# A change to a kernel

A Trainium2 kernel in raw Bass. Each change is traced through the code before it is run; then its result is given, and at the end why.

## The inputs

From the reference program:

~~~python
D_MODEL = 1024
BATCH = 1
SEQ = 512
DEPTH = 2
MLA_HEADS = 8
QK_NOPE_DIM = 64
QK_ROPE_DIM = 32
V_HEAD_DIM = 64
Q_LORA_RANK = 384
KV_LORA_RANK = 256
ROPE_THETA = 10000.0
Q_BLOCK = 128
MLA_WIDTH = MLA_HEADS * V_HEAD_DIM
POOL_WINDOWS = (2, 4, 8, 16)
POOL_GROUP_DIM = 64
POOL_WIDTH = len(POOL_WINDOWS) * POOL_GROUP_DIM
SG_HEADS = 4
SG_HEAD_DIM = 64
SG_WIDTH = SG_HEADS * SG_HEAD_DIM
SG_CHUNK = 128
D_MIX = MLA_WIDTH + POOL_WIDTH + SG_WIDTH
IN_COLS = Q_LORA_RANK + KV_LORA_RANK + QK_ROPE_DIM + POOL_WIDTH + 2 * SG_WIDTH
D_FF = -(-(8 * D_MODEL) // (3 * 256)) * 256
EPS = 1e-6
GRID_W = 64
CTX_LEN = 256
N_EVEN = (DEPTH + 1) // 2
N_ODD = DEPTH // 2
H_A = 4
DK_A = 128
DV_A = 128
H_B = 4
DK_B = 64
DV_B = 128
CONV_W = 3
CHUNK = 32
MIX_W = H_A * DV_A + H_B * DV_B
N_HEADS_C = 8
N_KV_C = 2
GROUP_C = N_HEADS_C // N_KV_C
HEAD_DIM = 128
AXIS_DIM = HEAD_DIM // 2
D_QKV_C = (N_HEADS_C + 2 * N_KV_C) * HEAD_DIM
D_FF_2 = ((8 * D_MODEL // 3 + 255) // 256) * 256
def setup_inputs(seed=0):
    out = dict(first_inputs(seed))
    for name, value in second_inputs(seed + 1).items():
        if name != "x":
            out[name + "_2"] = value
    return out
def setup_inputs(seed=0):
    import zlib
    import numpy as np
    out = dict(_drawn_inputs(seed))
    spreads = {}
    factors = {'q_norm': 8.0,
     'kv_norm': 6.834,
     'norm_g_2': 2.742,
     'hgrn_lb_2': 4.798,
     'ab_out_g_2': 8.0,
     'attn_qk_g_2': 8.0}
    for name, (base, spread) in spreads.items():
        noise = np.random.default_rng([zlib.crc32(name.encode()), seed]).standard_normal(out[name].shape)
        drawn = base * np.exp(spread * noise) if base else spread * noise
        out[name] = __import__('jax').numpy.asarray(drawn.astype(out[name].dtype))
    for name, factor in factors.items():
        out[name] = (out[name] * factor).astype(out[name].dtype)
    return out
~~~

## The kernel

This version passes the check below. Parts that the changes do not touch are left out, as marked.

~~~python
from contextlib import ExitStack, contextmanager
import numpy as np
import concourse.bass as bass
from concourse import mybir
F32 = mybir.dt.float32
F32R = mybir.dt.float32r
I32 = mybir.dt.int32
ALU = mybir.AluOpType
ACT = mybir.ActivationFunctionType
AX = mybir.AxisListType
P = 128
T = 512
TC = 256
D = 1024
KD = D // P
# ... lines 16 to 23 left out
FT = F // P
QUARTERS = (6, 6, 6, 4)
SLOT = 2048
# ... lines 27 to 34 left out
    def did(self, engine, *names):
        self.n[engine] = self.n.get(engine, 0) + 1
        self.also(engine, *names)
        return 1
# ... lines 39 to 42 left out
    def at(self, engine, name, i=None):
        marks, bodies = self.known
        if not marks:
            return 1
        n, loop = marks[engine, name]
        if loop is None:
            return n
        body, times = bodies[engine, loop]
        return n + (times - 1 if i is None else i) * body
# ... lines 52 to 66 left out
    def turns(self, engine, handle, name, times, done=0):
# ... lines 68 to 76 left out
    cols = {}
# ... lines 78 to 88 left out
    col = np.zeros((P, 4))
# ... lines 90 to 125 left out
    at, parts = {}, []
    for name, a in cols.items():
        a = np.ascontiguousarray(a, np.float32)
        at[name] = (sum(x.shape[1] for x in parts), a.shape[1])
        parts.append(a)
    return np.concatenate(parts, axis=1), at
def build(nc, a, out, scratch, known):
    tally = Tally(known)
    did, at, now = tally.did, tally.at, tally.now
    ctx = ExitStack()
    with ctx:
        lowest = (nc.sbuf_base + 31) // 32 * 32
        top = nc.sbuf_base + nc.sbuf_bytes_remaining
        def size(shape):
            return 4 * int(np.prod(shape[1:]))
# ... lines 141 to 144 left out
        def keep(name, shape, dtype=F32):
            t = place(name, shape, dtype, cursor[0])
            cursor[0] += (size(shape) + 31) // 32 * 32
            return t
        def lay(start, *wanted):
            made = []
            for name, shape, dtype in wanted:
                made.append(place(name, shape, dtype, start))
                start += (size(shape) + 31) // 32 * 32
            return (*made, start)
        xT = keep("xT", [P, KD, T])
        hH, hL = keep("hH", [P, KD, T], F32R), keep("hL", [P, KD, T], F32R)
        raw = [keep(f"raw{s}", [P, SLOT]) for s in range(2)]
        WH = [keep(f"WH{s}", [P, SLOT], F32R) for s in range(2)]
        WL = [keep(f"WL{s}", [P, SLOT], F32R) for s in range(2)]
        sq = keep("sq", [P, 2, T])
        ht = keep("ht", [P, 2, T])
        rstd = keep("rstd", [P, T])
        ncol, eps = keep("ncol", [P, 40]), keep("eps", [P, 1])
        ident, ones = keep("ident", [P, P]), keep("ones", [P, P])
# ... lines 165 to 168 left out
        mod, ada_b = keep("mod", [P, DEPTH, 6 * KD, 2]), keep("ada_b", [P, DEPTH, 6 * KD, 2])
        cvec = keep("cvec", [P, KD, 2])
        g_n = keep("g_n", [P, DEPTH, 4, KD])
# ... lines 172 to 177 stand in the diff
        mids, steps = keep("mids", [P, 2, T // CHUNK + 2]), keep("steps", [P, 4, TC // CHUNK])
        arena = cursor[0]
        trig, stage = lay(arena + size([P, 2, T]), ("trig", [P, T], F32))
# ... lines 181 to 217 left out
        class Latent:
            def __init__(self):
# ... lines 220 to 228 left out
                whole = part + 2 * size([P, HA, N])
                self.braw, _ = lay(last, f("braw", HA, N + 2))
# ... lines 231 to 236 stand in the diff
                self.states, logs = [], inner
                for z in range(2):
# ... lines 239 to 296 left out
        PT_ = Latent()
        PC = ContextPass()
# ... lines 299 to 301 left out
        held = {"ra": ra_wk[0:64, :], "wk": ra_wk[64:128, :], "rb": rb_em[0:64, :], "em": rb_em[64:128, :], "wi": PT_.bg[0:64, :],
                "ig": ht[0:64, 0, :], "lf": ht[0:64, 1, :], "e": sq[0:64, 0, :], "bl": sq[0:64, 1, :], "m": rstd[0:64, :]}
# ... lines 304 to 309 stand in the diff
            lasting, ("kl", [P, 2, T], F32), ("vl", [P, 4, 2 * P], F32), ("qc", [P, NH, T], F32), ("pj", [P, 4, T + TC], F32),
            ("ptj", [P, 2, T + TC], F32), ("cos2", [P, T], F32), ("sin2", [P, T], F32), ("swap2", [P, P], F32), ("jcol", [P, 4, 8], F32))
        j_y, j_tail = lay(j_end, ("j_y", [P, KD, T], F32))
        j_qH, _ = lay(j_end, ("j_qH", [P, NH, T], F32R))
        j_kH, c_kH, _ = lay(j_tail, ("j_kH", [P, 2, T], F32R), ("c_kH", [P, 2, TC], F32R))
# ... lines 315 to 320 stand in the diff
        xtok, _ = lay(lasting + 28 * 1024, ("xtok", [P, 4, D], F32))
        gdiag, _ = lay(arena, ("gdiag", [P, KD, P], F32))
        G = [ctx.enter_context(nc.psum_tensor(f"G{i}", [P, 512], F32)) for i in range(4)]
        pairs = [ctx.enter_context(nc.psum_tensor(name, [P, 1024], F32)) for name in ("SS", "MM")]
        S, M = ([pair[:, 512 * i:512 * i + 512] for i in range(2)] for pair in pairs)
        JOINT = [pair[:, T - TC:T + T] for pair in pairs]
        IN_BANKS = {"b0.n1", "b0.n2", "b1.n1", "t.n1", "t.n2", "m.n1", "m.n2"}
        def scaled_rows(n, temp, k, cols):
            return (S[1], M[0])[k % 2][:, 0:cols] if n in IN_BANKS else temp[:, k % 2, 0:cols]
# ... lines 330 to 334 left out
        def sem(name):
            return ctx.enter_context(nc.semaphore(name))
        pe_done, act_done, dve_done = sem("pe_done"), sem("act_done"), sem("dve_done")
        raw_loaded = [[sem(f"raw_loaded{b}_{part}") for part in range(2)] for b in range(2)]
        weights_hi, weights_lo = sem("weights_hi"), sem("weights_lo")
        x_loaded = [sem(f"x_loaded{t}") for t in range(4)]
        early_loaded, gains_loaded, turns_loaded, pooling_loaded = sem("early_loaded"), sem("gains_loaded"), sem("turns_loaded"), sem("pooling_loaded")
        consts_loaded, sides_loaded = sem("consts_loaded"), sem("sides_loaded")
# ... lines 343 to 348 stand in the diff
                    for q, n in enumerate(QUARTERS) for part in ("gu", "dn")]
        def columns_of(p):
            return [(f"{p}.ab", 12, SLOT), (f"{p}.ab12", 1, KD * P), (f"{p}.ab13", 4, SLOT)]
        first, size_of = {}, []
# ... lines 353 to 363 left out
        for name, n, cols in names:
            first[name] = len(size_of)
            size_of += [cols] * n
        CHUNKS = len(size_of)
# ... lines 368 to 398 left out
        passes = {"c": (0, 0, 1), "t": (1, 0, 0), "k": (2, 1, 1), "m": (3, 1, 0)}
        def shift(p, part):
            _, l, v = passes[p]
            return lambda k: mod[:, l, part * KD + k, v:v + 1]
# ... lines 403 to 411 left out
        def _(sp):
# ... lines 413 to 420 left out
            def columns(c, w, c0, cols=2 * P):
                view = slot(c, KD, cols)(raw)
                src = w[:, bass.ds(c0, cols)].rearrange("(k p) m -> p k m", p=P)
                return [(view[:, 2 * q:2 * q + 2, :], src[:, 2 * q:2 * q + 2, :]) for q in range(4)]
            def modulation(c):
                if c not in half_of:
                    return
# ... lines 428 to 434 stand in the diff
                sp.dma_start(weights[h % 2][:, :, :], rows.rearrange("(k p) m -> p k m", p=P)).then_inc(ada_loaded[h % 2], 16)
# ... lines 436 to 440 left out
            def feed_forward(n, w_g, g0, w_u, u0, w_d):
                for q, count in enumerate(QUARTERS):
                    for j in range(count):
                        t = first_tile[q] + j
                        c = first[f"{n}.gu{q}"] + j
                        view = raw[c % 2][:, :].rearrange("p (t k m) -> p t k m", t=2, k=KD)
# ... lines 447 to 454 left out
                    for c in range(first[f"{n}.dn{q}"], first[f"{n}.dn{q}"] + (4 if count == 6 else 2)):
                        cols = size_of[c] // count
                        o = (c - first[f"{n}.dn{q}"]) * cols
                        view = slot(c, count, cols)(raw)
# ... lines 459 to 563 left out
        def _(pool):
# ... lines 565 to 588 left out
            def low_parts(c0, c1):
                for c in range(c0, c1):
                    for part, cut in enumerate(parts(c)):
                        pool.wait_ge(weights_hi, 2 * c + part + 1)
                        nc.gpsimd.tensor_tensor(WL[c % 2][:, cut], raw[c % 2][:, cut], WH[c % 2][:, cut].bitcast(F32), ALU.subtract)\
                            .then_inc(weights_lo, 1)
# ... lines 595 to 614 left out
            cut2 = first["c.o"] + 2
            low_parts(cut1, cut2)
# ... lines 617 to 628 stand in the diff
        @block.scalar
        def _(act):
            def here():
                return now("act")
            hi_made = [0]
            def hi(c):
# ... lines 635 to 640 left out
                for part, cut in enumerate(parts(c)):
                    act.wait_ge(raw_loaded[c % 2][part], come(c, part))
                    nc.scalar.activation(WH[c % 2][:, cut], raw[c % 2][:, cut], ACT.Copy).then_inc(weights_hi, 1)
            def square(n, k, src, fresh):
                fresh(k)
                if k >= 2:
                    act.wait_ge(pe_done, at("pe", f"{n}.sq{k - 2}"))
                elif stats_before[0]:
                    act.wait_ge(pe_done, at("pe", stats_before[0]))
# ... lines 650 to 663 stand in the diff
                if k == 0:
                    if stats_before[0]:
                        act.wait_ge(pe_done, at("pe", stats_before[0]))
                    dst = rstd[:, 0:src.shape[-1]]
                else:
                    if k >= 3:
                        act.wait_ge(dve_done, at("dve", f"{n}.ad{k - 2}"))
                    dst = sq[:, k % 2, 0:src.shape[-1]]
                nc.scalar.activation(dst, src, ACT.Square).then_inc(act_done, did("act", f"{n}.sq{k}"))
            def stats(n, K, src, fresh, cols=T, k0=0):
                for k in range(k0, K):
# ... lines 675 to 683 stand in the diff
                        act.wait_ge(pe_done, at("pe", free)) if free else None
                    if shift:
# ... lines 686 to 691 stand in the diff
                        t = first_tile[q] + j
                        act.wait_ge(pe_done, at("pe", f"{n}.gate{t}"))
# ... lines 694 to 953 left out
            def final_square(k):
# ... lines 955 to 957 left out
                nc.scalar.activation(sq[:, k % 2, :] if k else rstd[:, :], xT[:, k, :], ACT.Square).then_inc(act_done, did("act", f"fin.sqA{k}"))
                nc.scalar.activation(gained[:, 1 + k % 2 if k else 0, :], xT[:, k, :], ACT.Square, scale=g_final[:, k:k + 1])\
# ... lines 960 to 966 stand in the diff
                h, i = divmod(q, 4)
                act.wait_ge(pe_done, at("pe", f"m.pv{q}"))
                nc.scalar.activation(hH[:, h, i * P:i * P + P], G[2 * (q % 2) + 1][:, TC:TC + P], ACT.Copy).then_inc(act_done, did("act", f"m.oH{q}"))
# ... lines 970 to 1249 left out
            def projected(n, y, N, K, after=()):
                c = first[f"{n}.o"]
                for k in range(K):
                    act.wait_ge(pe_done, at("pe", f"{n}.o{k}"))
# ... lines 1254 to 1259 stand in the diff
                        if at_k == k:
                            then()
            def ended(n, y, N, which):
                if which == 1:
                    stats(f"{n}.y1", KD, None, None, N, k0=KD)
                else:
# ... lines 1266 to 1288 stand in the diff
            projected("c", PC.y, TC, KD, ((3, final_roots), (5, lambda: turned_context(2))))
            rounded("t.n1", KD, hH, f"c.o{KD - 1}", T, shift("t", 0), late=first["t.ab"] + 1)
            turned_context(3)
            act.dma_start(scratch[0], xT[:, :, :].rearrange("p k t -> p (k t)")).then_inc(x_out, 16)
# ... lines 1293 to 1371 left out
        def _(dve):
            V = nc.vector
            def here():
                return now("dve")
            def mean(n, cols=T):
                added_sums(n, cols)
                roots(n, cols)
                dve.wait_ge(pe_done, at("pe", f"{n}.bc"))
# ... lines 1380 to 1383 left out
            def added_sum(n, k, cols=T):
                if k:
                    dve.wait_ge(act_done, at("act", f"{n}.sq{k}"))
                    if k > 1:
                        dve.wait_ge(dve_done, at("dve", f"{n}.ad{k - 1}"))
                    V.tensor_tensor(rstd[:, 0:cols], rstd[:, 0:cols], sq[:, k % 2, 0:cols], ALU.add).then_inc(dve_done, did("dve", f"{n}.ad{k}"))
            def roots(n, cols=T):
# ... lines 1391 to 1397 stand in the diff
            def norming(n, K, src, gain, H, L, cols=T, shift=None, temp=ht):
                def rest(k):
                    dve.wait_ge(act_done, at("act", f"{n}.H{k}"))
                    if shift:
                        V.scalar_tensor_tensor(L[:, k, 0:cols], scaled_rows(n, temp, k, cols), shift(k), H[:, k, 0:cols].bitcast(F32), ALU.add, ALU.subtract)\
                            .then_inc(dve_done, did("dve", f"{n}.L{k}"))
                    else:
                        V.tensor_tensor(L[:, k, 0:cols], scaled_rows(n, temp, k, cols), H[:, k, 0:cols].bitcast(F32), ALU.subtract)\
                            .then_inc(dve_done, did("dve", f"{n}.L{k}"))
# ... lines 1407 to 1673 left out
            def gain(p, r):
                return lambda k: mcols[:, passes[p][0], r, k:k + 1]
# ... lines 1676 to 1928 left out
                def rest(k):
                    dve.wait_ge(act_done, at("act", f"c.m.H{k}"))
                    own(V.tensor_tensor(hL[:, k, 0:N], ht[:, k % 2, 0:N], hH[:, k, 0:N].bitcast(F32), ALU.subtract), f"m.L{k}")
# ... lines 1932 to 1953 left out
            def final_add(k):
# ... lines 1955 to 1957 left out
                V.tensor_tensor(rstd[:, :], rstd[:, :], sq[:, k % 2, :], ALU.add).then_inc(dve_done, did("dve", f"fin.adA{k}"))
# ... lines 1959 to 1962 left out
            roots("fin")
            dve.wait_ge(dve_done, here())
# ... lines 1965 to 1970 stand in the diff
            for k in range(KD):
                V.scalar_tensor_tensor(xT[:, k, :], xT[:, k, :], g_final[:, k:k + 1], M[0][:, :], ALU.mult, ALU.mult)\
                    .then_inc(dve_done, did("dve", f"fin.{k}"))
            def added(n, which, y, x, g, N):
                mean(f"{n}.y{which}", N)
                add_to(n, which, y, x, g, N)
            def add_to(n, which, y, x, g, N, k0=0, k1=KD, temp=ht, bank=M[1]):
                for k in range(k0, k1):
# ... lines 1979 to 1983 left out
                    if k == 0 and (n, which) in back:
# ... lines 1985 to 1995 stand in the diff
                    roots("m.y2")
                    for t in range(4):
                        for half in range(2):
                            dve.wait_ge(pe_done, at("pe", f"out.{t}{half}"))
                            dve.wait_ge(dve_done, here())
                            o = xtok[:, t, half * 512:half * 512 + 512]
                            V.scalar_tensor_tensor(o, OUT[t][half][:, :], ncol[:, t:t + 1], o, ALU.mult, ALU.add).then_inc(dve_done, did("dve", f"out.{t}{half}"))
                else:
                    added(n, 2, ps.y2, x, gain(p, 3), N)
# ... lines 2005 to 2340 left out
            dve.wait_ge(pe_done, at("pe", "t.n1.bc"))
            dve.wait_ge(act_done, at("act", "ctx.5"))
            normed("t.n1", KD, lambda k: xT[:, k, :], gain("t", 0), hH, hL, T, shift("t", 0))
            latent_columns()
            recurrence = latent_recurrence()
# ... lines 2346 to 2353 stand in the diff
            dve.wait_ge(axial_loaded, 16 * 3)
# ... lines 2355 to 2392 left out
            for s in range(4 * NH + 4):
# ... lines 2394 to 2401 left out
                if s < 4 * NH:
                    dve.wait_ge(pe_done, at("pe", f"m.sc{s}"))
                    dve.wait_ge(dve_done, here())
                    col = jcol[:, s % 4, :]
# ... lines 2406 to 2408 left out
                if 1 <= s <= 4 * NH:
                    q = s - 1
                    col = jcol[:, q % 4, :]
                    dve.wait_ge(act_done, at("act", f"m.exp{q}"))
                    V.reciprocal(col[:, 7:8], col[:, 4:5]).then_inc(dve_done, did("dve", f"m.rs_{q}"))
                    if 6 <= s < 10:
# ... lines 2415 to 2426 stand in the diff
            def three(dst, K, left, right):
                for k in range(K):
                    (lh, ll), (rh, rl) = left(k), right(k)
                    for j, (x, y) in enumerate(((lh, rh), (lh, rl), (ll, rh))):
                        last = mm(dst, x, y, start=(k == 0 and j == 0), stop=(k == K - 1 and j == 2))
                return last
            def streamed(c, groups, joint=False):
# ... lines 2434 to 2440 left out
                for i, (dst, K, view, X, mark) in enumerate(groups):
                    for k in range(K):
# ... lines 2443 to 2449 stand in the diff
                    for i, (dst, left, right, mark) in enumerate(groups):
                        (lh, ll), (rh, rl) = left(k), right(k)
                        for j, (x, y) in enumerate(((lh, rh), (lh, rl), (ll, rh))):
# ... lines 2453 to 2458 stand in the diff
                if n == "t.m" and k == HEAD_ORDER[1]:
                    turned_head(HA - 1)
                pe.wait_ge(act_done, at("act", f"{n}.H{k}"))
                pe.wait_ge(dve_done, at("dve", f"{n}.L{k}"))
            def weights_of(c, view):
                return lambda k: (view(WH[c % 2], k), view(WL[c % 2], k))
            def features(H, L, cols=T):
                return lambda k: (H[:, k, 0:cols], L[:, k, 0:cols])
            def chunk(c):
                pe.wait_ge(weights_lo, 2 * c + 2)
            stats_before = [None]
            AWAKE = {"b0.n1", "b0.n2", "b1.n1", "t.y1", "t.n2", "t.y2", "m.n1", "m.y1", "m.n2", "m.y2"}
            def keep_busy(n, times):
                if n in AWAKE:
                    if n == "t.n1":
                        pe.wait_ge(act_done, at("act", "ctx.7"))
                    for _ in range(times):
                        mm(S[0][:, 0:P], ident[:, :], ident[:, :], start=True, stop=True)
# ... lines 2477 to 2485 left out
            def added_columns(n, K, cols=T):
                pe.wait_ge(dve_done, at("dve", f"{n}.ad{K - 2}"))
                for t in range(cols // P):
                    mm(M[0][:, t:t + 1], rstd[:, t * P:t * P + P], ones[:, 0:1], start=(t == 0), stop=False)
                pe.wait_ge(act_done, at("act", f"{n}.sq{K - 1}"))
# ... lines 2491 to 2497 stand in the diff
            def row_columns(n):
                pe.wait_ge(act_done, at("act", f"{n}.row"))
                for t in range(T // P):
# ... lines 2501 to 2510 stand in the diff
                if stats_before[0]:
                    pe.wait_ge(dve_done, at("dve", stats_before[0]))
                if n in ADDED:
                    added_columns(n, K, cols)
# ... lines 2515 to 2527 stand in the diff
                stats_before[0] = f"{n}.rec"
            def spread_roots(n, cols=T):
                keep_busy(n, 2)
                pe.wait_ge(dve_done, at("dve", f"{n}.rec"))
                to_all(M[1][:, 0:cols], 0).then_inc(pe_done, did("pe", f"{n}.bc"))
            def to_all(dst, col):
                for t in range(dst.shape[-1] // P):
                    last = mm(dst[:, t * P:t * P + P], ncol[:, col + t:col + t + 1].broadcast_to([P, P]), ident[:, :], start=True, stop=True)
                return last
            def stats(n, K, cols=T):
                feature_sums(n, K, cols)
                spread_roots(n, cols)
            def blocks(cols):
                return lambda b: (lambda w, k: w[:, 0:KD * cols].rearrange("p (k m) -> p k m", k=KD)[:, k, b * P:b * P + P])
# ... lines 2542 to 2545 left out
            def sums(p):
# ... lines 2547 to 2558 left out
            def feed_forward(n, N=T, FH=FH, FL=FL, freed=(), between=iter(())):
# ... lines 2560 to 2566 left out
                for q, count in enumerate(QUARTERS):
                    for j in range(count):
# ... lines 2569 to 2571 left out
                        free_banks()
                        if t == 0:
                            chunk(c)
                            opening(f"{n}.n2", KD, [(dst, weights_of(c, view), X, mark) for dst, _, view, _, mark in groups])
                        else:
                            streamed(c, groups)
                        tally.also("pe", f"used.{c}")
                        freed.append((("act", f"{n}.silu{t}"), ("dve", f"{n}.hf{t}")))
                        sums_after(c)
                        next(between, None)
                    cols = size_of[first[f"{n}.dn{q}"]] // count
                    for k in range(0, KD, 2):
# ... lines 2584 to 2586 left out
                        b0 = (2 * (FT % 2) + k) % 4 if count == 4 else k % 4
# ... lines 2588 to 3205 left out
            def key_values():
# ... lines 3207 to 3234 left out
                pe.wait_ge(dve_done, at("dve", stats_before[0]))
                for t in range(4):
                    last = mm(M[0][:, t:t + 1], sq[:, 0, t * P:t * P + P], ones[:, 0:1], start=True, stop=True)
                last.then_inc(pe_done, did("pe", "k.nk.sum"))
                stats_before[0] = "k.nk.rec"
# ... lines 3240 to 3245 stand in the diff
                    chunk(c)
                    opening(f"{n}.m", KD, [(out_bank(n, b)[:, 0:N], weights_of(c, blocks(2 * P)(b)), features(hH, hL, N), f"{n}.o{b}") for b in range(2)])
                    tally.also("pe", f"used.{c}")
                for k in range(2, KD):
                    c = first[f"{n}.o"] + k // 2
                    if k % 2 == 0:
                        chunk(c)
                    if n == "t" and k == 2:
# ... lines 3254 to 3260 stand in the diff
                        if at_k == k:
# ... lines 3262 to 3269 stand in the diff
            def context_again(half):
                pe.wait_ge(ctx_loaded, 32)
# ... lines 3272 to 3438 left out
    table, at = tables()
# ... lines 3440 to 3453 left out
~~~

## The check

Each version is built for the chip and then run in the instruction-level simulator with its race detector on. The run must end, and the outputs must be finite and agree with the reference within bounds. A version can fail by a data race, a semaphore race, a deadlock, NaN or inf, wrong values, a read of memory that it has not written, or a refusal by the build. The simulator fills memory that was never written with NaN and refuses most reads of bytes that still belong to an earlier tile. The race detector takes semaphore waits and drains, with what follows from them, as order. Queue order serves between TensorE's matmuls and transposes, except in the row-tile case below; on another engine it does not order a compute instruction's write after an earlier compute instruction's read, whatever the distance. It also counts as data races, when nothing orders them, two engines on one PSUM bank and 32-partition quadrant, reads included; two matmuls from different row tiles of one tiling mode into one bank and quadrant; and two Pool instructions in which different Q7 cores both read or both write the same 16 partitions, the cores being counted from each operand's start partition. A wait on an engine's compute instruction covers its earlier compute instructions. Most reads of SBUF or PSUM bytes last written under another tensor's name are refused, padding included.

## Change 1, to the kernel above

~~~diff
--- before.py
+++ after.py
@@ -172,6 +172,7 @@
         mcols = keep("mcols", [P, 4, 4, KD])
         lbe, lbs, lb, lb1 = keep("lbe", [P, 2, 3, HA]), keep("lbs", [P, 2, HA]), keep("lb", [P, 2, HA]), keep("lb1", [P, 2, HA])
         lbn = keep("lbn", [P, 2, HA])
+        squared_x = keep("squared_x", [P, 2, 4])
         conv, g_ab, g_qk, gate_b = keep("conv", [P, 3, 4]), keep("g_ab", [P, KD]), keep("g_qk", [P, 2]), keep("gate_b", [16, 1])
         mlast = keep("mlast", [64, 1])
         dec = keep("dec", [P, 2, 4])
@@ -231,6 +232,7 @@
                 self.ways, _ = lay(whole, f("both", 2, N // P, P))
                 self.y, _ = lay(whole, f("y", KD, N))
                 self.last, self.part = last, part
+                self.five_at = last - size([P, 5, N])
                 row = size([P, N])
                 self.both = [lay(part + k * row, fr(x, N))[0] for k, x in ((0, "rb_both"), (1, "wi_both"))]
                 inner = h_region + 14 * 1024
@@ -304,6 +306,7 @@
         HEAD_ORDER = (2, 5, 6, 0, 1, 3, 4, 7)
         def out_bank(n, k):
             return G[(k + 2) % 4 if n == "t" else k % 4]
+        FRESH_ROWS = {"t": 0, "m": KD}
         SPREAD_SLOTS = {9: 0, 10: 1, 13: 2, 14: 3}
         HEAD_COLS = 160
         j_kl, j_vl, j_qc, j_pm, j_ptj, cos2, sin2, swap2, jcol, j_end = lay(
@@ -315,6 +318,8 @@
         c_kL, _ = lay(arena, ("c_kL", [P, 2, TC], F32R))
         j_kL, _ = lay(lasting, ("j_kL", [P, 2, T], F32R))
         j_qL, _ = lay(lasting + size([P, 2, T]) + size([P, 4, 2 * P]), ("j_qL", [P, NH, T], F32R))
+        five_rows = {"t": lay(PT_.five_at, ("t_five", [P, 5, T], F32))[0],
+                     "m": lay(j_tail + size([P, 2, T]) + size([P, 2, TC]), ("m_five", [P, 5, T], F32))[0]}
         in_parts = lambda g: (j_qH[:, g, :], j_qL[:, g, :]) if g < NH else (j_kH[:, g - NH, :], j_kL[:, g - NH, :])
         PM = Pass("m", T, lasting)
         xin, _ = lay(latents, ("xin", [P, 4, D], F32))
@@ -343,6 +348,7 @@
         stored, pool_done = sem("stored"), sem("pool_done")
         ada_loaded = [sem("ada_loaded0"), sem("ada_loaded1")]
         consts2_loaded, ctx_loaded, axial_loaded = sem("consts2_loaded"), sem("ctx_loaded"), sem("axial_loaded")
+        x_added = sem("x_added")
         x_out, x_back, ctx_out, ctx_back = sem("x_out"), sem("x_back"), sem("ctx_out"), sem("ctx_back")
         def halves(name):
             return [(f"{name}.{part}{q}", n if part == "gu" else n // 3 * 2 if n == 6 else 2, SLOT if part == "gu" or n == 4 else 2 * n * P)
@@ -428,7 +434,7 @@
                 h = half_of[c]
                 l, block, _, weights, _ = piece(h // 2)
                 if c == first["t.gu0"]:
-                    sp.wait_ge(dve_done, at("dve", "t.x1.7"))
+                    sp.wait_ge(x_added, FRESH_ROWS["t"] + KD)
                 if h >= 2:
                     sp.wait_ge(dve_done, at("dve", f"ada.{h - 2}"))
                 rows = a["ada_w_2"][l][KD // 2 * P * (h % 2):KD // 2 * P * (h % 2 + 1), block * 4 * P:block * 4 * P + 4 * P]
@@ -617,12 +623,22 @@
             pool.wait_ge(pe_done, at("pe", "b1.dn.last"))
             pool.dma_start(ctxin2[:, :, :], a["ctx_2"][0].rearrange("(t p) d -> p t d", p=P)).then_inc(ctx_loaded, 16)
             cut3 = first["m.qkv"] + 2
-            low_parts(cut2, cut3)
+            def fresh_rows(n):
+                for k in range(KD):
+                    pool.wait_ge(dve_done, at("dve", f"{n}.d1.{k}"))
+                    nc.gpsimd.tensor_tensor(xT[:, k, :], xT[:, k, :], ht[:, k % 2, :], ALU.add).then_inc(x_added, 1)
+            seam = first["t.o"] + 5
+            low_parts(cut2, seam)
+            fresh_rows("t")
+            low_parts(seam, cut3)
             pool.wait_ge(dve_done, at("dve", "t.x2.7"))
             for dst, name in ((cos2[:, :], "cos2"), (sin2[:, :], "sin2"), (swap2[:, :], "swap2")):
                 c0, n = a["at"][name]
                 pool.dma_start(dst, a["tables"][:, c0:c0 + n]).then_inc(axial_loaded, 16)
-            low_parts(cut3, CHUNKS)
+            seam = first["m.o"] + 5
+            low_parts(cut3, seam)
+            fresh_rows("m")
+            low_parts(seam, CHUNKS)
         EARLY = {"b1.n1": {1: (0, 1), 2: (2, 3), 3: (4, 5)}, "m.y2": {1: (0, 1), 2: (2, 3), 3: (4, 5)}, "t.y2": {2: (0, 1, 2, 3), 3: (4, 5)}}
         ADDED = {*(f"b{l}.n{i}" for l in range(DEPTH) for i in (1, 2)), "fin", "c.n1", "t.n1", "c.n2", "k.n1",
                  *(f"{n}.y{i}" for n in "ctm" for i in (1, 2))}
@@ -650,14 +666,20 @@
                 nc.scalar.activation(sq[:, k % 2, 0:src.shape[-1]], src, ACT.Square).then_inc(act_done, did("act", f"{n}.sq{k}"))
             stats_before = [None]
             def root(n, count, width, bank=M[0]):
-                if n in ("t.n2", "m.n2", "m.n1"):
+                if n == "m.n1":
                     act.wait_ge(pe_done, at("pe", f"{n}.sq{KD - 1}"))
                     nc.scalar.activation(rstd[0:1, :], M[0][0:1, :], ACT.Copy).then_inc(act_done, did("act", f"{n}.row"))
                 act.wait_ge(pe_done, at("pe", f"{n}.sum"))
                 if root_before[0]:
                     act.wait_ge(pe_done, at("pe", root_before[0]))
-                nc.scalar.activation(bank[:, 0:count], bank[:, 0:count], ACT.Sqrt, bias=eps[:, 0:1], scale=1.0 / width).then_inc(act_done, did("act", f"{n}.root"))
+                result = ncol[:, 12:12 + count] if n == "m.n1" else bank[:, 0:count]
+                nc.scalar.activation(result, bank[:, 0:count], ACT.Sqrt, bias=eps[:, 0:1], scale=1.0 / width).then_inc(act_done, did("act", f"{n}.root"))
                 root_before[0] = f"{n}.bc"
+            def root_of_fresh(n):
+                act.wait_ge(dve_done, at("dve", f"{n}.n2.var"))
+                nc.scalar.activation(ncol[:, 12:16], squared_x[:, int(n == "m"), :], ACT.Sqrt, bias=eps[:, 0:1], scale=1.0 / D)\
+                    .then_inc(act_done, did("act", f"{n}.n2.root"))
+                root_before[0] = f"{n}.n2.bc"
             root_before = [None]
             def added_square(n, k, src, fresh):
                 fresh(k)
@@ -675,9 +697,9 @@
                     (added_square if n in ADDED else square)(n, k, src(k), fresh)
                 stats_before[0] = f"{n}.sum"
                 root(n, cols // P, K * P)
-            def rounded(n, K, H, free, cols=T, shift=None, k0=0, temp=ht, late=None):
+            def rounded(n, K, H, free, cols=T, shift=None, k0=0, temp=ht, late=None, late_at=None, then=None):
                 for k in range(k0, K):
-                    if k == (0 if n in IN_BANKS and n != "b0.n1" else 2) and late is not None:
+                    if k == (late_at or (0 if n in IN_BANKS and n != "b0.n1" else 2)) and late is not None:
                         hi(late)
                     act.wait_ge(dve_done, at("dve", f"{n}.h{k}"))
                     if k == 0:
@@ -686,6 +708,11 @@
                         nc.scalar.activation(H[:, k, 0:cols], scaled_rows(n, temp, k, cols), ACT.Identity, bias=shift(k)).then_inc(act_done, did("act", f"{n}.H{k}"))
                     else:
                         nc.scalar.activation(H[:, k, 0:cols], scaled_rows(n, temp, k, cols), ACT.Copy).then_inc(act_done, did("act", f"{n}.H{k}"))
+                    if then and k >= 2:
+                        then(k - 2)
+                if then:
+                    then(K - 2)
+                    then(K - 1)
             def feed_forward(n, silu=silu, N=T, between=iter(()), last=None):
                 for q, count in enumerate(QUARTERS):
                     for j in range(count):
@@ -960,7 +987,7 @@
                     .then_inc(act_done, did("act", f"fin.sqB{k}"))
             def final_roots():
                 root("fin", T // P, D)
-                act.wait_ge(dve_done, at("dve", "t.n1.var"))
+                act.wait_ge(dve_done, at("dve", "t.n1.kept"))
                 nc.scalar.activation(ncol[:, 12:16], ncol[:, 12:16], ACT.Sqrt, bias=eps[:, 0:1], scale=1.0 / D).then_inc(act_done, did("act", "t.n1.root"))
                 root_before[0] = "t.n1.bc"
             def joint_high(q):
@@ -1254,6 +1281,12 @@
                     nc.scalar.activation(y[:, k, :], out_bank(n, k)[:, 0:N], ACT.Copy).then_inc(act_done, did("act", f"{n}.y{k}"))
                     if n != "c":
                         added_square(f"{n}.y1", k, y[:, k, :], lambda k: act.wait_ge(act_done, at("act", f"{n}.y{k}")))
+                        if k == 0:
+                            act.wait_ge(dve_done, at("dve", f"{n}.cols"))
+                        if k >= 3:
+                            act.wait_ge(dve_done, at("dve", f"{n}.y1.cad{k - 2}"))
+                        nc.scalar.activation(five_rows[n][:, k % 2 if k else 2, :], y[:, k, :], ACT.Square, scale=mcols[:, passes[n][0], 1, k:k + 1])\
+                            .then_inc(act_done, did("act", f"{n}.y1.c{k}"))
                     if k % 2 and k < KD - 1:
                         hi(c + 2 + k // 2)
                     for at_k, then in after:
@@ -1266,23 +1299,12 @@
                     stats(f"{n}.y2", KD, lambda k: y[:, k, :], lambda k: act.wait_ge(dve_done, at("dve", f"{n}.down3.{k}")), N, k0=6)
             def kept_tokens(k):
                 act.wait_ge(pe_done, at("pe", f"m.xt{k}"))
-                nc.scalar.activation(xtok[:, :, k * P:k * P + P], G[k % 4][:, :].rearrange("p (t f) -> p t f", t=4), ACT.Copy)\
+                nc.scalar.activation(xtok[:, :, k * P:k * P + P], G[2 + k % 2][:, :].rearrange("p (t f) -> p t f", t=4), ACT.Copy)\
                     .then_inc(act_done, did("act", f"m.xt{k}"))
             def second_half(ps, x, between=iter(())):
                 n, N = ps.n, ps.N
-                fresh = lambda k: act.wait_ge(dve_done, at("dve", f"{n}.x1.{k}"))
-                if n == "m":
-                    for k in range(KD):
-                        square("m.n2", k, x[:, k, :], fresh)
-                        if k >= 2:
-                            kept_tokens(k - 2)
-                    stats_before[0] = "m.n2.sum"
-                    root("m.n2", T // P, D)
-                    kept_tokens(KD - 2)
-                    kept_tokens(KD - 1)
-                else:
-                    stats(f"{n}.n2", KD, lambda k: x[:, k, :], fresh, N)
-                rounded(f"{n}.n2", KD, hH, f"{n}.o{KD - 1}", N, shift(n, 3), late=first[f"{n}.o"] + 5)
+                root_of_fresh(n)
+                rounded(f"{n}.n2", KD, hH, f"{n}.o{KD - 1}", N, shift(n, 3), late=first[f"{n}.o"] + 5, late_at=6, then=kept_tokens if n == "m" else None)
                 feed_forward(n, ps.silu, N, between, (f"{n}.y2", lambda n, k: (ps.y2[:, k, :], lambda k: act.wait_ge(dve_done, at("dve", f"{n}.down3.{k}")))))
                 ended(n, ps.y2, N, 2)
             stats_before[0] = "fin.sum"
@@ -1391,7 +1413,9 @@
                 dve.wait_ge(act_done, at("act", f"{n}.root"))
                 if here():
                     dve.wait_ge(dve_done, here())
-                V.reciprocal(ncol[:, 0:cols // P], M[0][:, 0:cols // P]).then_inc(dve_done, did("dve", f"{n}.rec"))
+                V.reciprocal(ncol[:, 0:cols // P], ncol[:, 12:16] if n == "m.n1" else M[0][:, 0:cols // P]).then_inc(dve_done, did("dve", f"{n}.rec"))
+                if n == "m.n1":
+                    V.tensor_copy(squared_x[:, 1, :], M[0][:, 0:4]).then_inc(dve_done, did("dve", "m.n1.kept"))
             def normed(*what):
                 for _ in norming(*what):
                     pass
@@ -1965,6 +1989,8 @@
             V.tensor_tensor(ncol[:, 8:12], ncol[:, 0:4], ncol[:, 0:4], ALU.mult).then_inc(dve_done, did("dve", "fin.rec2"))
             dve.wait_ge(dve_done, here())
             V.tensor_tensor(ncol[:, 12:16], M[0][:, 4:8], ncol[:, 8:12], ALU.mult).then_inc(dve_done, did("dve", "t.n1.var"))
+            dve.wait_ge(dve_done, here())
+            V.tensor_copy(squared_x[:, 0, :], ncol[:, 12:16]).then_inc(dve_done, did("dve", "t.n1.kept"))
             dve.wait_ge(act_done, at("act", "t.n1.root"))
             V.reciprocal(ncol[:, 4:8], ncol[:, 12:16]).then_inc(dve_done, did("dve", "t.n1.rec"))
             dve.wait_ge(pe_done, at("pe", "fin.bc"))
@@ -1985,11 +2011,69 @@
                         dve.wait_ge(back[n, which], 16)
                     dve.wait_ge(dve_done, here())
                     V.tensor_tensor(x[:, k, :], x[:, k, :], temp[:, k % 2, 0:N], ALU.add).then_inc(dve_done, did("dve", f"{n}.x{which}.{k}"))
-            back = {("t", 1): x_back, ("c", 2): ctx_back}
-            def second_half(ps, x, p, between=iter(())):
+            back = {("c", 2): ctx_back}
+            def crossed_sums(n, y, x, k):
+                total, product = five_rows[n][:, 3, :], five_rows[n][:, 4, :]
+                if k == 0 and n == "t":
+                    dve.wait_ge(x_back, 16)
+                dve.wait_ge(act_done, at("act", f"{n}.y{k}"))
+                dve.wait_ge(dve_done, here())
+                V.scalar_tensor_tensor(product if k else total, x[:, k, :], gain(n, 1)(k), y[:, k, :], ALU.mult, ALU.mult).then_inc(dve_done, did("dve", f"{n}.y1.b{k}"))
+                if 0 < k < KD - 1:
+                    dve.wait_ge(dve_done, here())
+                    V.tensor_tensor(total, total, product, ALU.add).then_inc(dve_done, did("dve", f"{n}.y1.bad{k}"))
+            def fresh_sums(n, y, x):
+                for k in range(KD):
+                    if k < KD - 1:
+                        added_sum(f"{n}.y1", k)
+                    if 0 < k < KD - 1:
+                        dve.wait_ge(act_done, at("act", f"{n}.y1.c{k}"))
+                        if k > 1:
+                            dve.wait_ge(dve_done, at("dve", f"{n}.y1.cad{k - 1}"))
+                        V.tensor_tensor(five_rows[n][:, 2, :], five_rows[n][:, 2, :], five_rows[n][:, k % 2, :], ALU.add).then_inc(dve_done, did("dve", f"{n}.y1.cad{k}"))
+                    for b in ({3: (0, 1), 4: (2, 3), 5: (4, 5), 6: (6,), 7: (7,)}.get(k, ()) if n == "t" else (k,)):
+                        crossed_sums(n, y, x, b)
+            def fresh_normed(n, y, x):
+                r, crossed, gained_sums, both = ncol[:, 0:4], S[1][:, 0:4], S[1][:, 4:8], ncol[:, 4:8]
+                gy, gx, sh = gain(n, 1), gain(n, 2), shift(n, 3)
+                def update(k):
+                    V.scalar_tensor_tensor(ht[:, k % 2, :], y[:, k, :], gy(k), M[1][:, :], ALU.mult, ALU.mult).then_inc(dve_done, did("dve", f"{n}.d1.{k}"))
+                def rest(k):
+                    dve.wait_ge(act_done, at("act", f"{n}.n2.H{k}"))
+                    V.scalar_tensor_tensor(hL[:, k, :], scaled_rows(f"{n}.n2", ht, k, T), sh(k), hH[:, k, :].bitcast(F32), ALU.add, ALU.subtract)\
+                        .then_inc(dve_done, did("dve", f"{n}.n2.L{k}"))
+                roots(f"{n}.y1")
+                dve.wait_ge(pe_done, at("pe", f"{n}.y1.sums"))
+                dve.wait_ge(dve_done, here())
+                V.tensor_tensor(both, gained_sums, r, ALU.mult).then_inc(dve_done, did("dve", f"{n}.n2.cr"))
+                dve.wait_ge(dve_done, here())
+                V.scalar_tensor_tensor(both, crossed, 2.0, both, ALU.mult, ALU.add).then_inc(dve_done, did("dve", f"{n}.n2.b"))
+                dve.wait_ge(dve_done, here())
+                V.tensor_tensor(both, both, r, ALU.mult).then_inc(dve_done, did("dve", f"{n}.n2.br"))
+                dve.wait_ge(dve_done, here())
+                V.tensor_tensor(both, both, squared_x[:, int(n == "m"), :], ALU.add).then_inc(dve_done, did("dve", f"{n}.n2.abr"))
+                dve.wait_ge(dve_done, here())
+                V.tensor_scalar(squared_x[:, int(n == "m"), :], both, 0.0, None, ALU.max).then_inc(dve_done, did("dve", f"{n}.n2.var"))
+                dve.wait_ge(pe_done, at("pe", f"{n}.y1.bc"))
+                update(0)
+                dve.wait_ge(act_done, at("act", f"{n}.n2.root"))
+                V.reciprocal(ncol[:, 8:12], ncol[:, 12:16]).then_inc(dve_done, did("dve", f"{n}.n2.rec"))
+                update(1)
+                dve.wait_ge(pe_done, at("pe", f"{n}.n2.bc"))
+                for k in range(KD):
+                    dve.wait_ge(x_added, FRESH_ROWS[n] + k + 1)
+                    if k >= 2:
+                        dve.wait_ge(dve_done, at("dve", f"{n}.n2.L{k - 2}"))
+                    V.scalar_tensor_tensor(scaled_rows(f"{n}.n2", ht, k, T), x[:, k, :], gx(k), S[0][:, :], ALU.mult, ALU.mult).then_inc(dve_done, did("dve", f"{n}.n2.h{k}"))
+                    if k + 2 < KD:
+                        update(k + 2)
+                    if k >= 1:
+                        rest(k - 1)
+                rest(KD - 1)
+            def second_half(ps, x, p, y1, between=iter(())):
                 n, N = ps.n, ps.N
-                mean(f"{n}.n2", N)
-                normed(f"{n}.n2", KD, lambda k: x[:, k, :], gain(p, 2), hH, hL, N, shift(p, 3))
+                fresh_sums(n, y1, x)
+                fresh_normed(n, y1, x)
                 feed_forward(n, ps.y2, N, ps.FH, ps.FL, ps.silu, fresh=True, between=between, last=f"{n}.y2")
                 if n == "m":
                     added_sums("m.y2")
@@ -2346,8 +2430,7 @@
             next(recurrence)
             context_feed_forward(recurrence)
             latent_heads()
-            added("t", 1, PT_.y, xT, gain("t", 1), T)
-            second_half(PT_, xT, "t", key_values())
+            second_half(PT_, xT, "t", PT_.y, key_values())
             columns("m", range(4))
             mean("m.n1")
             normed("m.n1", KD, lambda k: xT[:, k, :], gain("m", 0), hH, hL, T, shift("m", 0))
@@ -2415,12 +2498,11 @@
                         head_low(s - 2)
                     dve.wait_ge(dve_done, here())
                     V.tensor_scalar(j_pm[:, q % 4, :], j_pm[:, q % 4, :], col[:, 7:8], None, ALU.mult).then_inc(dve_done, did("dve", f"m.pn{q}"))
-            added("m", 1, j_y, xT, gain("m", 1), T)
             def last_gains():
                 for k in range(KD):
                     yield
                     V.tensor_scalar(gdiag[:, k, :], ident[:, :], gain("m", 3)(k), None, ALU.mult).then_inc(dve_done, did("dve", f"gdiag{k}"))
-            second_half(PM, xT, "m", last_gains())
+            second_half(PM, xT, "m", j_y, last_gains())
         @block.tensor
         def _(pe):
             mm = nc.tensor.matmul
@@ -2443,7 +2525,8 @@
                         last = mm(dst, view(WL[c % 2], k), X(k)[0], start=False, stop=(k == K - 1 and not (joint and i == 0)))
                     last.then_inc(pe_done, did("pe", mark))
             def opening(n, K, groups, joint=False):
-                keep_busy(n, 8)
+                if n not in ("t.n2", "m.n2"):
+                    keep_busy(n, 8)
                 order = HEAD_ORDER if n == "t.m" else range(K)
                 for k in order:
                     came(n, k)
@@ -2453,6 +2536,8 @@
                             last = mm(dst, x, y, start=(k == order[0] and j == 0 and not (joint and i)), stop=(k == K - 1 and j == 2 and not (joint and i == 0)))
                         if k == K - 1:
                             last.then_inc(pe_done, did("pe", mark))
+                    if n == "m.n2":
+                        turned_residual(k)
             def came(n, k):
                 if n == "b0.n1" and k == KD // 2:
                     pe.wait_ge(weights_lo, 2)
@@ -2491,7 +2576,7 @@
                 for t in range(cols // P):
                     last = mm(M[0][:, t:t + 1], sq[:, (K - 1) % 2, t * P:t * P + P], ones[:, 0:1], start=False, stop=(t == cols // P - 1))
                 last.then_inc(pe_done, did("pe", f"{n}.sum"))
-            ROWS = {"t.n2", "m.n2", "m.n1"}
+            ROWS = {"m.n1"}
             def row_sums(n, k):
                 pe.wait_ge(act_done, at("act", f"{n}.sq{k}"))
                 mm(M[0][0:1, :], ones[:, 0:1], sq[:, k % 2, :], start=(k == 0), stop=(k == KD - 1)).then_inc(pe_done, did("pe", f"{n}.sq{k}"))
@@ -2501,10 +2586,11 @@
                     last = mm(M[0][:, t:t + 1], rstd[0:1, t * P:t * P + P], ones[0:1, 0:1], start=(t == 0), stop=(t == T // P - 1))
                 last.then_inc(pe_done, did("pe", f"{n}.sum"))
             def turned_residual(k):
-                if k >= 4:
-                    pe.wait_ge(act_done, at("act", f"m.xt{k - 4}"))
+                pe.wait_ge(x_added, FRESH_ROWS["m"] + k + 1)
+                if k >= 2:
+                    pe.wait_ge(act_done, at("act", f"m.xt{k - 2}"))
                 for t in range(4):
-                    last = nc.tensor.transpose(G[k % 4][:, t * P:t * P + P], xT[:, k, t * P:t * P + P], ident[:, :])
+                    last = nc.tensor.transpose(G[2 + k % 2][:, t * P:t * P + P], xT[:, k, t * P:t * P + P], ident[:, :])
                 last.then_inc(pe_done, did("pe", f"m.xt{k}"))
             def feature_sums(n, K, cols=T):
                 keep_busy(n, 8)
@@ -2515,13 +2601,8 @@
                 elif n in ROWS:
                     for k in range(K):
                         row_sums(n, k)
-                        if n != "m.n2":
-                            keep_busy(n, 1)
-                        elif k < KD - 1:
-                            turned_residual(k)
+                        keep_busy(n, 1)
                     row_columns(n)
-                    if n == "m.n2":
-                        turned_residual(KD - 1)
                 else:
                     column_sums(n, K, cols, M[0], 0, lambda k: f"{n}.sq{k}")
                     tally.also("pe", f"{n}.sum")
@@ -3240,6 +3321,39 @@
                 yield
                 pe.wait_ge(dve_done, at("dve", "k.nk.rec"))
                 to_all(M[1][:, :], 0).then_inc(pe_done, did("pe", "k.nk.bc"))
+            def column_of(bank, col, rows, start, stop):
+                for t in range(4):
+                    last = mm(bank[:, col + t:col + t + 1], rows[:, t * P:t * P + P], ones[:, 0:1], start=start and t == 0, stop=stop and t == 3)
+                return last
+            def last_out(n, c):
+                k, view = KD - 1, blocks(2 * P)(1)
+                for q in range(KD):
+                    for j, (x, y) in enumerate(((WH, hH), (WH, hL), (WL, hH))):
+                        last = mm(out_bank(n, k)[:, :], view(x[c % 2], q), y[:, q, :], start=(q == 0 and j == 0), stop=(q == KD - 1 and j == 2))
+                    if q == KD - 2:
+                        if stats_before[0]:
+                            pe.wait_ge(dve_done, at("dve", stats_before[0]))
+                        pe.wait_ge(dve_done, at("dve", f"{n}.y1.ad{KD - 2}"))
+                        column_of(M[0], 0, rstd, True, False)
+                        pe.wait_ge(dve_done, at("dve", f"{n}.y1.cad{KD - 2}"))
+                        column_of(S[1], 4, five_rows[n][:, 2, :], True, False)
+                        pe.wait_ge(dve_done, at("dve", f"{n}.y1.bad{KD - 2}"))
+                        column_of(S[1], 0, five_rows[n][:, 3, :], False, False)
+                last.then_inc(pe_done, did("pe", f"{n}.o{k}"))
+            def fresh_columns(n):
+                keep_busy(f"{n}.y1", 4)
+                pe.wait_ge(act_done, at("act", f"{n}.y1.sq{KD - 1}"))
+                column_of(M[0], 0, sq[:, (KD - 1) % 2, :], False, True).then_inc(pe_done, did("pe", f"{n}.y1.sum"))
+                pe.wait_ge(dve_done, at("dve", f"{n}.y1.b{KD - 1}"))
+                column_of(S[1], 0, five_rows[n][:, 4, :], False, False)
+                pe.wait_ge(act_done, at("act", f"{n}.y1.c{KD - 1}"))
+                column_of(S[1], 4, five_rows[n][:, (KD - 1) % 2, :], False, True).then_inc(pe_done, did("pe", f"{n}.y1.sums"))
+                pe.wait_ge(dve_done, at("dve", f"{n}.y1.rec"))
+                to_all(M[1][:, :], 0).then_inc(pe_done, did("pe", f"{n}.y1.bc"))
+                keep_busy(f"{n}.n2", 8)
+                pe.wait_ge(dve_done, at("dve", f"{n}.n2.rec"))
+                to_all(S[0][:, :], 8).then_inc(pe_done, did("pe", f"{n}.n2.bc"))
+                stats_before[0] = f"{n}.n2.rec"
             def project_out(n, N, after=()):
                 c = first[f"{n}.o"]
                 if n != "m":
@@ -3254,7 +3368,10 @@
                         pe.wait_ge(dve_done, at("dve", f"c.down3.{KD - 1}"))
                     if k >= 4:
                         pe.wait_ge(act_done, at("act", f"{n}.y{k - 4}"))
-                    three(out_bank(n, k)[:, 0:N], KD, weights_of(c, blocks(2 * P)(k % 2)), features(hH, hL, N)).then_inc(pe_done, did("pe", f"{n}.o{k}"))
+                    if n != "c" and k == KD - 1:
+                        last_out(n, c)
+                    else:
+                        three(out_bank(n, k)[:, 0:N], KD, weights_of(c, blocks(2 * P)(k % 2)), features(hH, hL, N)).then_inc(pe_done, did("pe", f"{n}.o{k}"))
                     if k % 2 == 1:
                         tally.also("pe", f"used.{c}")
                     for at_k, then in after:
@@ -3262,8 +3379,7 @@
                             then()
             def second_half(ps, between=iter(())):
                 n, N = ps.n, ps.N
-                stats(f"{n}.y1", KD, N)
-                stats(f"{n}.n2", KD, N)
+                fresh_columns(n)
                 feed_forward(n, N, ps.FH, ps.FL, between=between)
                 if n != "m":
                     stats(f"{n}.y2", KD, N)
~~~

### Trace

1. The hunks in order, facts only.
- `squared_x` [P,2,4] is kept (32 bytes). `five_at` and `five_rows` add 10 KiB views for t and m. `FRESH_ROWS` and the semaphore `x_added` are new.
- SP's wait for the ada weights moves from `t.x1.7` to `x_added` >= 8.
- Pool adds `fresh_rows`, eight adds of ht into xT, for t and m.
- ACT: the m.n1 root goes to ncol[:,12:16]; `root_of_fresh` is new; `rounded` gets `late_at` and `then`; `projected` adds squares c{k}; `kept_tokens` reads G[2 + k % 2].
- DVE: `kept` copies, `crossed_sums`, `fresh_sums` and `fresh_normed` come in; `added(..., 1, ...)` goes.
- PE: `turned_residual` moves into the m.n2 `opening`, with banks G[2] and G[3]; `last_out` and `fresh_columns` use M[0], S[1], M[1], S[0].

2. Arithmetic. The new row is x + gy*y*r. DVE forms C*r, then 2B + C*r, times r, plus A. A is the raw sum of x squared: for t it is `t.n1.var`, for m it is M[0][:,0:4], which the m.n1 root no longer overwrites. Both later take scale=1/D. The values agree.

3. Do the columns in S[1] accumulate correctly? `column_of(S[1], 4, ..., True, False)` clears the bank's bits at t=0. Columns 5 to 7 and 0 to 3 find clear bits and overwrite, as the Trainium skill's PSUM page states for a matmul without first_mm. The tails in `fresh_columns` then add. M[0] follows the same pattern.

4. five_rows by hand. c0 goes to row 2, c1 to row 1, c2 to row 0, and c3 to row 1 after `cad1`, which read it. c7 goes to row 1 after `cad5`, and PE reads row (KD-1)%2 = 1. Row 3 holds b0. Row 4 holds b1 and then b2, each after `dve.wait_ge(dve_done, here())`, which covers the preceding bad. b7 stays in row 4 for PE. All rows are written before they are read. The address of `PT_.last` and the mark `{n}.cols` stand in lines left out.

5. ht and xT between DVE and Pool. update(0) and update(1) fill both ht rows. Trip k waits `x_added` >= base+k+1, then update(k+2) writes ht[k%2], which Pool has finished reading. At k=5, update(7) writes row 1 after add 5. Pool's write of xT[k] follows `d1.k`, which comes after the crossed reads. The base is 0 for t and 8 for m, and only Pool increments. No semaphore race here.

6. Can Pool block the weights? The t seam is t.o+5, so the low part of t.o+4 comes before `fresh_rows`. Its high part comes from ACT at k=5 in `projected` (c+2+2). PE's first gate needs only that chunk. ACT makes t.o+5 at k==6 and needs nothing from its low part. No cycle is visible.

7. ncol. The row-sum root writes 0:4 through rec, `both` is 4:8, n2.rec is 8:12 and the roots are 12:16. `to_all(S[0], 8)` reads 8:12 after `n2.rec`. `final_roots` waits `t.n1.kept` before overwriting 12:16. These close.

8. The m.n1 copy. `V.tensor_copy(squared_x[:, 1, :], M[0][:, 0:4])` is issued after `m.n1.rec`. PE's bc waits only for rec, so DVE's wait on `m.n1.bc` does not cover the copy. `scaled_rows("m.n1", ..)` puts k=1 in M[0]. What orders the h1 write after the copy's read? Vector queue order does not count for a write after a read. The body of `norming` that issues h0 and h1 is left out, so this stays open. If it has the shape of `fresh_normed`, h1 precedes `rest(0)` and nothing covers the copy.

9. G banks for m. Before the change, ACT ran all eight `kept_tokens` before H0, so PE's wait on `m.n2.H0` covered every transposed read. Now the ACT order is, at k=6, hi(m.o+5), H6, xt4; at k=7, H7, xt5; then xt6, xt7.
PE in `opening` at k=7: it waits H7 and L7, runs the last matmuls of t=0, then `turned_residual(7)` waits `m.xt5` and writes G[3].

10. Next on PE is t=1. `b0 = (2 * (FT % 2) + k) % 4` shows two banks per tile, alternating, so t=0 has G[0] and G[1] and t=1 has G[2] and G[3]. The t=1 matmuls overwrite G[2], which ACT reads in xt6, and G[3], which it reads in xt7. Which wait covers those reads?
- `chunk`, or a wait on the high weights, for m.o+5 leads back to ACT's hi at k==6, which precedes xt6 and xt7.
- H7 and L7 precede them too.
- `turned_residual(7)` covers only xt5.
- `freed` holds one entry when t=1 begins, silu0 with hf0. Those belong to the other two banks, and a ring of two pairs has no cause to wait for them here. The body of `free_banks` is left out, but it was not altered, and earlier it had no need of an xt mark.
So PE writes G[2] with no visible order against ACT's xt6 read: one bank, the same quadrants, two engines. The PSUM page counts that as a collision.

11. Does t have the same trouble? Its transposes do not exist. Its out banks are (k+2)%4 and their y reads precede `y1.sum`. No.

12. The remaining places. S[0] is written by `keep_busy` only before the n2 broadcast, since `opening` skips it for n2. h_k in S[1] or M[0] is reused after `rest(k-2)` waited for ACT. `root_of_fresh` reads squared_x after `n2.var`. Pool's operands are all SBUF. `tensor_scalar` and the DVE PSUM operands take at most one PSUM tensor each: `gained_sums` from S[1] and r from ncol, and h_k reads only S[0] from PSUM. These are legal.

13. Weighing. Two places lack order on the printed lines: the m.n1 copy against h1 in M[0], met first, and xt6/xt7 in G[2]/G[3] against the second gate tile. Each could be closed only by an unprinted line. Values, space growth and progress look sound. The forecast is a data race on a PSUM bank.

Verdict before the run: it fails with a data race (chance of passing: 33 in 100).

### Result

The version failed with a data race.

~~~text
PsumBankConflict: PSUM bank conflict (core 0): Activation READ(G2) and the earlier PE WRITE(G2) both use PSUM bank 2, partitions 0-31, and nothing orders them: the earlier instruction is PE instruction #13103 and engine Activation is only synchronized with PE instructions through #13084.
Prior Instruction I-28182 :  PE Matmult out=[dt.float32@G2_set:[[512, 128], [1, 512]]] in=[dt.float32r@hH_50_set+2048:[[4096, 128], [1, 512]], dt.float32r@WH1_55_set+512:[[2048, 128], [1, 128]]] start_tensor_calc=False stop_tensor_calc=False tile_size=(128, 128) tile_position=(0, 0) 
Current Instruction I-6652 : ACT Activation wait:S[pe_done]>=1042 out=[dt.float32@xtok_252_set+768:[[4096, 128], [1024, 4], [1, 128]]] in=[dt.float32@G2_set:[[512, 128], [1, 512]], 0, 1, 0] func=ActivationFunctionType.Copy  update:S[act_done]++1
~~~

## Trying a fix

Step 10 found it. The ACT side is `kept_tokens(6)`: `xtok` offset 768 is 6 * 128. The PE side, #13103, multiplies `hH` tile 4 (offset 2048) into G2. It lies 19 past #13084: six opening matmuls, four transposes, nine of tile t=1. PE needs `m.xt7` first. Step 8's copy also moves ahead of `m.n1.rec`.

~~~diff
--- before.py
+++ after.py
@@ -1414,7 +1414,7 @@
                 if here():
                     dve.wait_ge(dve_done, here())
-                V.reciprocal(ncol[:, 0:cols // P], ncol[:, 12:16] if n == "m.n1" else M[0][:, 0:cols // P]).then_inc(dve_done, did("dve", f"{n}.rec"))
                 if n == "m.n1":
                     V.tensor_copy(squared_x[:, 1, :], M[0][:, 0:4]).then_inc(dve_done, did("dve", "m.n1.kept"))
+                V.reciprocal(ncol[:, 0:cols // P], ncol[:, 12:16] if n == "m.n1" else M[0][:, 0:cols // P]).then_inc(dve_done, did("dve", f"{n}.rec"))
             def normed(*what):
                 for _ in norming(*what):
@@ -2539,4 +2539,6 @@
                     if n == "m.n2":
                         turned_residual(k)
+                if n == "m.n2":
+                    pe.wait_ge(act_done, at("act", f"m.xt{KD - 1}"))
             def came(n, k):
                 if n == "b0.n1" and k == KD // 2:
~~~

The wait on `m.xt7` covers both last reads of G[2] and G[3] before tile t=1 begins. It closes no cycle: after `H7` ACT needs only transposes that PE has already issued. With the copy ahead of `m.n1.rec`, the wait on `m.n1.bc` covers it too. No bytes are added, and the marks are recounted. The risk is a later fault that the first one hid, in the feed forward or the closing `out` additions. Chance of passing: 77 in 100.

The patched version passed the check.

The run confirms, for the check, that the added order suffices; the patched version was not run on a chip. The wait on `m.xt7` cures the fault and covers G[3] too. It is one step wider than G[2] needs: `m.xt6` would cover the reads of G[2], and the matmuls into G[2] now also wait for `kept_tokens(7)`, which reads only G[3]. The moved copy rests on step 8's guess at the left-out body of `norming`. No run tested that hunk alone, so its need is not proven.

## Why change 1 failed

The deciding rule is that two engines may not use one PSUM bank and quadrant unordered; it is in the check and on the Trainium skill's PSUM page. Before the change all eight `kept_tokens` preceded `rounded`, so PE's wait for `m.n2.H0` covered them. A chip is exposed too: that page gives error 1004 and wrong read data, and late reads would copy matmul sums into `xtok` (not run).

The trace in hindsight. The forecast was right, by the right cause. Steps 9 and 10 decided it. Step 10 inferred the gate banks from the down projection's `b0` line and guessed that `free_banks` has no xt wait; the message bears out both for G[2].

Step 8 rested on the left-out body of `norming`. The run of the failing version reported the G2 pair and nothing of the m.n1 copy, which comes earlier in the program, so the check likely finds that copy ordered, and step 13's "met first" likely does not hold. The xt7 pair on G[3] is likely the same fault, though unreported. The pass of the patched version also settles, for the check, step 4's unseen address and `cols` mark.

To carry over. When PSUM evacuations move from before to after the results that another engine waits for, list the last reads of each bank and find the wait that covers them before another engine next uses that bank in the same quadrant, here TensorE's next write.
